# A change to a kernel

A Trainium2 kernel in raw Bass. Each change is traced through the code before it is run; then its result is given, and at the end why.

## The inputs

From the reference program:

~~~python
D_MODEL = 1024
BATCH = 1
SEQ = 1024
DEPTH = 1
ATTN_HEADS = 16
ATTN_KV_HEADS = 4
ATTN_HEAD_DIM = 64
ATTN_GROUPS = ATTN_HEADS // ATTN_KV_HEADS
ATTN_WIDTH = ATTN_HEADS * ATTN_HEAD_DIM
ATTN_KV_WIDTH = ATTN_KV_HEADS * ATTN_HEAD_DIM
WINDOW = 128
ATTN_BLOCK = 128
MLSTM_HEADS = 8
MLSTM_QK_DIM = 64
MLSTM_V_DIM = 128
MLSTM_QK_WIDTH = MLSTM_HEADS * MLSTM_QK_DIM
MLSTM_V_WIDTH = MLSTM_HEADS * MLSTM_V_DIM
MLSTM_CHUNK = 64
CONV_WIDTH = 4
FORGET_BIAS_LO = 3.0
FORGET_BIAS_HI = 6.0
M_INIT = -1e30
RMS_EPS = 1e-6
SPLIT_SIZES = (ATTN_WIDTH, ATTN_KV_WIDTH, ATTN_KV_WIDTH, ATTN_WIDTH,
               MLSTM_QK_WIDTH, MLSTM_QK_WIDTH, MLSTM_V_WIDTH, MLSTM_HEADS, MLSTM_HEADS,
               MLSTM_V_WIDTH, MLSTM_V_WIDTH, D_MODEL, D_MODEL)
SPLIT_IDX = tuple(sum(SPLIT_SIZES[:i + 1]) for i in range(len(SPLIT_SIZES) - 1))
PROJ_WIDTH = sum(SPLIT_SIZES)
F_GATE_OFFSET = sum(SPLIT_SIZES[:8])
kernel_name = 'hybrid_swa_sink_mlstm_gated_merge'
def setup_inputs(seed: int = 0) -> dict:
    key = jax.random.key(seed)
    ks = jax.random.split(key, 12)
    nrm = jax.random.normal
    x = nrm(ks[0], (BATCH, SEQ, D_MODEL), jnp.float32)
    norm_w = 1.0 + 0.02 * nrm(ks[1], (DEPTH, D_MODEL), jnp.float32)
    w_in = nrm(ks[2], (DEPTH, D_MODEL, PROJ_WIDTH), jnp.float32) * (D_MODEL ** -0.5)
    b_in = 0.01 * nrm(ks[3], (DEPTH, PROJ_WIDTH), jnp.float32)
    b_in = b_in.at[:, F_GATE_OFFSET:F_GATE_OFFSET + MLSTM_HEADS].add(
        jnp.linspace(FORGET_BIAS_LO, FORGET_BIAS_HI, MLSTM_HEADS, dtype=jnp.float32))
    attn_sinks = 0.5 * nrm(ks[4], (DEPTH, ATTN_HEADS), jnp.float32)
    conv_w = nrm(ks[5], (DEPTH, CONV_WIDTH, 2 * MLSTM_QK_WIDTH), jnp.float32) * (CONV_WIDTH ** -0.5)
    conv_b = 0.01 * nrm(ks[6], (DEPTH, 2 * MLSTM_QK_WIDTH), jnp.float32)
    mlstm_norm_w = 1.0 + 0.02 * nrm(ks[7], (DEPTH, MLSTM_V_WIDTH), jnp.float32)
    w_branch_attn = nrm(ks[8], (DEPTH, ATTN_WIDTH, D_MODEL), jnp.float32) * (ATTN_WIDTH ** -0.5)
    w_branch_mlstm = nrm(ks[9], (DEPTH, MLSTM_V_WIDTH, D_MODEL), jnp.float32) * (MLSTM_V_WIDTH ** -0.5)
    w_out = nrm(ks[10], (DEPTH, D_MODEL, D_MODEL), jnp.float32) * (D_MODEL ** -0.5)
    final_norm_w = 1.0 + 0.02 * nrm(ks[11], (D_MODEL,), jnp.float32)
    return {'x': x, 'norm_w': norm_w, 'w_in': w_in, 'b_in': b_in, 'attn_sinks': attn_sinks,
            'conv_w': conv_w, 'conv_b': conv_b, 'mlstm_norm_w': mlstm_norm_w,
            'w_branch_attn': w_branch_attn, 'w_branch_mlstm': w_branch_mlstm,
            'w_out': w_out, 'final_norm_w': final_norm_w}
def setup_inputs(seed=0):
    import zlib
    import numpy as np
    out = dict(_drawn_inputs(seed))
    spreads = {}
    factors = {'norm_w': 6.757,
     'attn_sinks': 200.0,
     'conv_b': 64.0,
     'mlstm_norm_w': 110.849,
     'final_norm_w': 22.621}
    for name, (base, spread) in spreads.items():
        noise = np.random.default_rng([zlib.crc32(name.encode()), seed]).standard_normal(out[name].shape)
        drawn = base * np.exp(spread * noise) if base else spread * noise
        out[name] = __import__('jax').numpy.asarray(drawn.astype(out[name].dtype))
    for name, factor in factors.items():
        out[name] = (out[name] * factor).astype(out[name].dtype)
    return out
~~~

## The kernel

This version passes the check below. Parts that the changes do not touch are left out, as marked.

~~~python
import concourse.bass as bass
from concourse import mybir
from contextlib import ExitStack
F32 = mybir.dt.float32
F32R = mybir.dt.float32r
BF16 = mybir.dt.bfloat16
I8 = mybir.dt.int8
ALU = mybir.AluOpType
ACT = mybir.ActivationFunctionType
AXX = mybir.AxisListType.X
ds = bass.ds
P = 128
D = 1024
T = 1024
KT = D // P
NB = T // P
HEADS, KV, HD = 16, 4, 64
GR = HEADS // KV
MH, MK, MV = 8, 64, 128
# ... lines 20 to 22 left out
BANK = 512
Q0, K0, V0, Z0 = 0, 1024, 1280, 1536
MQ0, MK0, MV0, MI0, MF0, MO0, MZ0, GA0, GM0 = 2560, 3072, 3584, 4608, 4616, 4624, 5648, 6672, 7696
R_Q, R_K, R_V, R_Z, R_MQ, R_MK, R_MV, R_O, R_MZ, R_GA, R_GM = 0, 8, 10, 12, 20, 24, 28, 36, 44, 52, 60
R_NORM, R_MNORM, R_CONVW, R_CONVB, ROWS = 68, 76, 84, 116, 124
S1, S2, S3, S4, S5 = 0, 5, 21, 37, 77
S6 = 85
TERMS = 3
MMS = 2 * KT * TERMS
# ... lines 32 to 37 left out
def later(i):
    return not (isinstance(i, int) and i == 0)
# ... lines 40 to 43 left out
def build(nc, x, norm_w, w_in, b_in, sinks, conv_w, conv_b, mnorm_w, wba, wbm, w_out, fnorm_w, out):
    ctx = ExitStack()
    with ctx:
        def sb(name, shape, dt=F32, stack=None):
            return (stack or ctx).enter_context(nc.sbuf_tensor(name, shape, dt))
        def sem(name):
            return ctx.enter_context(nc.semaphore(name))
# ... lines 51 to 55 left out
        ev = [sb(f"ev{s}", [P, T]) for s in range(2)]
        ident = sb("ident", [P, P])
        ident_b = sb("ident_b", [P, P], BF16)
        par = sb("par", [P, ROWS])
# ... lines 60 to 78 left out
        neg_max = sb("neg_max", [P, GR])
        sink_in = sb("sink_in", [P, GR])
        sink_exp = sb("sink_exp", [P, GR])
        row_sum = sb("row_sum", [P, GR])
        row_inv = sb("row_inv", [P, GR])
        tok_gate = sb("tok_gate", [P, NB, 4, 2])
# ... lines 85 to 87 left out
        den_inv = sb("den_inv", [P, NB, 2])
        def aliased(groups):
            made = []
            for g in groups:
# ... lines 92 to 119 stand in the diff
        parity_sel = pT_cur[0:MH, 1, :]
        (raw_q, raw_k, mq_pad, mk_T, v1, h_tok, gates, z_buf, tanh_buf, dmat, s_T, inter, k_w, state,
         c_heads, junk) = ml
        g_i, g_f, g_t1, g_t2, g_t3, g_t4, g_t5 = gt[:7]
        c_hi = gt[7]
        ps = ctx.enter_context(nc.psum_tensor("ps", [P, 8, BANK], F32))
        X = [4, 5, 6, 7]
        def dense_ps(t):
            return ps[:, 2 * slot(t):2 * slot(t) + 2, :].rearrange("p b n -> p (b n)")
        scr_a = nc.dram_tensor("branch_a_scratch", [KT, P, T], F32).ap()
        scr_g = nc.dram_tensor("tanh_gm_scratch", [KT, P, T], F32).ap()
# ... lines 131 to 136 left out
        tile_out = sem("tile_out")
# ... lines 138 to 147 left out
        g_log = sem("g_log")
        g_rows = sem("g_rows")
        g_exp = sem("g_exp")
        g_turned = sem("g_turned")
# ... lines 152 to 157 stand in the diff
        max_ready = sem("max_ready")
        exp_ready = sem("exp_ready")
        probs_ready = sem("probs_ready")
        probs_turned = sem("probs_turned")
        pT_ready = sem("pT_ready")
        pv_done = sem("pv_done")
        attn_ready = sem("attn_ready")
        z_tanh = sem("z_tanh")
        u_ready = sem("u_ready")
# ... lines 167 to 186 left out
        m_root = sem("m_root")
        m_h = sem("m_h")
        m_h_turned = sem("m_h_turned")
        mz_tanh = sem("mz_tanh")
# ... lines 191 to 200 stand in the diff
        mt_ready = sem("mt_ready")
        fn_in = sem("fn_in")
        x_again = [sem(f"x_again{s}") for s in range(2)]
        res_ready = sem("res_ready")
# ... lines 205 to 207 left out
        y_ready = sem("y_ready")
        y_out = [sem(f"y_out{s}") for s in range(2)]
        passed = sem("passed")
# ... lines 211 to 224 stand in the diff
            for row, src in ((R_Q, b_in[0:MI0]), (R_O, b_in[MO0:GM0 + D]), (R_NORM, norm_w),
                             (R_MNORM, mnorm_w), (R_CONVB, conv_b)):
                rows = src.shape[0] // P
                sp.dma_start(param_rows[row:row + rows, :], src.rearrange("(r n) -> r n", n=P)).then_inc(params_in, 16)
# ... lines 229 to 233 left out
            for i in range(4):
                sp.dma_start(xs[:, 2 * i:2 * i + 2, :], x_rows[:, 2 * i:2 * i + 2, :]).then_inc(x_in[i], 16)
# ... lines 236 to 238 left out
            def weights(t0, tiles):
                cols = [c if isinstance(c, int) else sp.snap(c) for _, _, c in tiles]
                need = [n if isinstance(n, int) else sp.snap(n) for n in (t0 + j - 1 for j, _, _ in tiles)]
                for (j, src, _), c, n in zip(tiles, cols, need):
                    until(sp, w_split, n)
                    sp.sem_inc(sp_passed, 1)
                    s = slot(S2 + j)
                    sp.dma_start(w_raw[:, s], src[:, :, ds(c, P)]).then_inc(w_in_sem[s], 16)
# ... lines 247 to 260 left out
                (8, w_cols, GM0 + 2 * P * p), (9, w_cols, GM0 + P + 2 * P * p)]))
            def branch_m_step(i):
                weights(S5 + 2 * i, [(0, wbm_cols, 2 * P * i), (1, wbm_cols, P + 2 * P * i)])
# ... lines 264 to 271 stand in the diff
                    if later(i):
# ... lines 273 to 285 stand in the diff
                done = [value(2 * i + j + 1) for j in range(2)]
                rows = [value(2 * i + j) for j in range(2)]
                ahead = [value(2 * i + j + 2) for j in range(2)]
# ... lines 289 to 295 stand in the diff
                    sp.dma_start(out_rows[:, ds(rows[j], 1), :].rearrange("p a n -> p (a n)"), ev[j][:])\
                        .then_inc(y_out[j], 16)
            out_step(0)
# ... lines 299 to 306 left out
        def _(pool):
# ... lines 308 to 368 left out
        def _(pe):
            def dense(t, s, lo, hi, rhs_hi=hT_hi, rhs_lo=hT_lo, gate=None):
                for m in range(lo, hi):
# ... lines 372 to 380 left out
                    mm = nc.tensor.matmul(ps[:, 2 * s + b, :], w[:, k, :], r_[:, k, b * BANK:(b + 1) * BANK],
# ... lines 382 to 387 left out
            nc.tensor.transpose(ps[:, X[3], 0:ROWS], param_rows[0:ROWS, :], ident[0:ROWS, 0:ROWS]).then_inc(params_T, 1)
            for half in range(2):
                for k in range(KT):
# ... lines 391 to 396 left out
                    for j in range(4):
                        t = 4 * half + j
                        mm = nc.tensor.transpose(ps[:, k, j * P:(j + 1) * P], xs[:, t, k * P:(k + 1) * P], ident[:])
                    mm.then_inc(x_turned, 1)
# ... lines 401 to 404 left out
            for c in range(NB):
                mm = nc.tensor.transpose(ps[:, X[c // 4], (c % 4) * P:(c % 4 + 1) * P],
                                         g_t4[:, c * P:(c + 1) * P], ident[:])
            nc.tensor.matmul(ps[:, X[2], 0:PAIRS * NB], parity_sel,
# ... lines 409 to 411 left out
            pe.wait_ge(tile_out, S2 - 1)
            for n, (buf, t) in enumerate(((ev[1], 3), (ev[0], 4))):
                until(pe, tile_out, t + 1)
                for c in range(NB):
                    mm = nc.tensor.transpose(ps[:, X[2 * n + c // 4], (c % 4) * P:(c % 4 + 1) * P],
                                             buf[:, c * P:(c + 1) * P], ident[:])
# ... lines 418 to 444 stand in the diff
                            pe.wait_ge(tile_out, t0 + 2)
                        else:
# ... lines 447 to 461 stand in the diff
                            o = ps[64 * r:64 * r + 64, X[3], 0:2 * P]
                            mm = nc.tensor.matmul(o, v_head[:, m, :], pT_cur[:, r:GR:2, :], start=True, stop=(m == 0))
# ... lines 464 to 469 stand in the diff
                dense(S3 + 1 + 2 * i, 0, 0, MMS, u_hi, u_lo, gate=u_split)
            looped(pe, KT, branch_a_step)
            def mlstm_step(p):
                t0 = S4 + 10 * p
                for j in range(4):
                    dense(t0 + j, slot(S4 + j), 0, MMS)
                done = [0]
                def more(hi):
                    lo = done[0]
                    for j in range(6):
                        a, b = max(lo, j * MMS), min(hi, (j + 1) * MMS)
                        if a < b:
                            dense(t0 + 4 + j, slot(S4 + j), a - j * MMS, b - j * MMS)
                    done[0] = hi
                def turn_v(j):
                    pe.wait_ge(tile_out, t0 + 3 + j)
                    for c in range(NB):
                        mm = nc.tensor.transpose(ps[:, X[2 * j + c // 4], (c % 4) * P:(c % 4 + 1) * P],
                                                 ev[j][:, c * P:(c + 1) * P], ident[:])
                    mm.then_inc(m_v_turned, 1)
                if later(p):
                    pe.wait_ge(u_ready, KV + p)
# ... lines 492 to 499 left out
                for c in range(NB):
# ... lines 501 to 509 left out
                    mm = nc.tensor.transpose(ps[:, X[1], 2 * P:3 * P], mk_T[:, tok], ident[:])
# ... lines 511 to 556 left out
        def _(act):
            A = nc.scalar.activation
# ... lines 559 to 561 left out
            for half in range(2):
                for j in range(4):
# ... lines 564 to 567 left out
                    ins = A(ev[0][:], xs[:, t, :], ACT.Square, accum_out=sumsq[:, t:t + 1])
# ... lines 569 to 571 left out
            for half in range(2):
                for k in range(KT):
                    act.wait_ge(x_turned, KT * half + k + 1)
                    A(hT_hi[:, k, half * BANK:(half + 1) * BANK], ps[:, k, :], ACT.Copy,
                      scale=par[:, R_NORM + k:R_NORM + k + 1]).then_inc(hT_hi_ready, 1)
            act.wait_ge(tile_done, 1)
            A(g_i[0:8, :], dense_ps(0)[0:8, :], ACT.Identity, bias=gate_bias[0:8, :])
            A(g_f[0:8, :], dense_ps(0)[32:40, :], ACT.Identity, bias=gate_bias[32:40, :]).then_inc(tile_out, 1)
# ... lines 580 to 584 left out
            A(g_t1[0:8, :], g_t1[0:8, :], ACT.Ln, bias=1.0).then_inc(g_log, 1)
            for t in (1, 2):
                act.wait_ge(tile_done, t + 1)
                for half in range(2):
                    g = 2 * (t - 1) + half
                    for r in range(2):
                        ins = A(k_dup[64 * r:64 * r + 64, g, :], dense_ps(t)[64 * half:64 * half + 64, :], ACT.Identity,
                                bias=par[64 * half:64 * half + 64, R_K + t - 1:R_K + t])
                ins.then_inc(tile_out, 1)
                if t == 1:
# ... lines 595 to 598 left out
                    A(decay[:], g_f[0:8, :].rearrange("h (c n) -> h c n", n=P)[:, :, P - 1], ACT.Exp)
                    act.drain()
                    for q in range(PAIRS):
                        ins = A(decay_rows[:, q, :], decay[:], ACT.Copy, scale=pair_mask[:, q, 0:1])
# ... lines 603 to 609 stand in the diff
                A(ev[t % 2][:], dense_ps(t), ACT.Identity, bias=par[:, R_V + t - 3:R_V + t - 2]).then_inc(tile_out, 1)
            def attention_step(g):
# ... lines 612 to 618 stand in the diff
                        act.wait_ge(u_ready, g)
                    else:
                        act.wait_ge(v_turned, 2)
# ... lines 622 to 645 stand in the diff
                z_tile(1)
            looped(act, KV, attention_step)
            act.wait_ge(u_ready, KV)
            act.wait_ge(pv_done, KV * NB)
            for k in range(KT):
                A(u_hi[:, k, :], U[:, k, :], ACT.Copy).then_inc(u_hi_ready, 1)
            def branch_a_step(i):
# ... lines 653 to 655 left out
                A(ev[0][:], dense_ps(S3), ACT.Tanh, scale=0.5, bias=par_half[:, ds(R_GA + i, 1)]).then_inc(tile_out, 1)
                act.wait_ge(tile_done, t0 + 2)
                until(act, branch_a_out, 16 * i)
                A(ev[1][:], dense_ps(S3 + 1), ACT.Copy).then_inc(tile_out, 1)
                act.wait_ge(branch_a, i + 1)
                act.dma_start(scr_a[ds(i, 1)].rearrange("a p n -> p (a n)"), ev[1][:]).then_inc(branch_a_out, 16)
            looped(act, KT, branch_a_step)
            def mlstm_step(p):
                t0 = S4 + 10 * p
                for j, (raw, row) in enumerate(((raw_q, R_MQ), (raw_k, R_MK))):
                    act.wait_ge(tile_done, t0 + 1 + j)
                    A(raw[:, 3:], dense_ps(S4 + j), ACT.Identity, bias=par[:, ds(row + p, 1)]).then_inc(tile_out, 1)
# ... lines 668 to 671 left out
                def v_tile(j):
# ... lines 673 to 677 left out
                    A(ev[j][:], dense_ps(S4 + j), ACT.Identity, bias=par[:, ds(R_MV + j + 2 * p, 1)]).then_inc(tile_out, 1)
# ... lines 679 to 714 left out
                for c in range(NB):
# ... lines 716 to 718 left out
                    for j in range(2):
                        ins = A(dmat[:, j, :], ps[:, X[0], j * P:(j + 1) * P], ACT.Exp, bias=tok_gate[:, c, 0, j:j + 1])
                    ins.then_inc(m_decay, 1)
                    if c:
                        act.wait_ge(m_state, 8 * p + c)
                        for j in range(2):
                            ins = A(inter[:, j, :], ps[:, X[3], j * (MV + 1):(j + 1) * (MV + 1)], ACT.Copy,
                                    scale=tok_gate[:, c, 1, j:j + 1])
                        ins.then_inc(m_inter, 1)
# ... lines 728 to 743 left out
            for k in range(KT):
                act.wait_ge(u_ready, KV + (k // 2) + 1)
                A(hT_hi[:, k, :], U[:, k, :], ACT.Copy).then_inc(u_hi_ready, 1)
            def branch_m_step(i):
                for j in range(2):
                    act.wait_ge(tile_done, S5 + 1 + j + 2 * i)
                    if not later(i):
                        act.wait_ge(gm_out[j], 16 * PAIRS)
                    else:
# ... lines 753 to 760 stand in the diff
            act.wait_ge(merged_ready, KT)
            act.wait_ge(tile_done, S6)
            def token_tile(n, j):
                A(mt_hi[j], merged[:, :, ds(P * n, P)], ACT.Copy).then_inc(mt_hi_ready, 1)
# ... lines 765 to 767 left out
            def out_step(i):
                for j in range(2):
                    act.wait_ge(tile_done, S6 + 1 + 2 * i + j)
                    if later(i):
                        act.wait_ge(y_out[j], 16 * i)
                    A(ev[j][:], dense_ps(S6 + j), ACT.Copy, scale=0.5).then_inc(tile_out, 1)
                    if not (isinstance(i, int) and i == NB // 2 - 1):
                        token_tile(2 * (i + 1) + j, j)
                    act.wait_ge(res_ready, 2 * i + j + 1)
                    A(squares, ev[j][:], ACT.Square, accum_out=sumsq[:, j:j + 1]).then_inc(res_sumsq, 1)
# ... lines 778 to 784 left out
        def _(dve):
            V = nc.vector
            for half in range(2):
                cols = rstd[:, 4 * half:4 * half + 4]
                dve.wait_ge(x_sumsq, half + 1)
                V.tensor_scalar(cols, sumsq[:, 4 * half:4 * half + 4], 1.0 / D, EPS, ALU.mult, ALU.add).then_inc(x_var, 1)
# ... lines 791 to 793 left out
                for j in range(4):
                    t = 4 * half + j
                    ins = V.tensor_scalar(xs[:, t, :], xs[:, t, :], rstd[:, t:t + 1], None, ALU.mult)
                ins.then_inc(x_norm, 1)
            for half in range(2):
                for k in range(KT):
                    part = slice(half * BANK, (half + 1) * BANK)
# ... lines 801 to 823 left out
            V.tensor_tensor(chunks(logf), chunks(g_t4[0:8, :]),
                            chunks(b_)[:, :, P - 1:P].to_broadcast([MH, NB, P]), ALU.add).then_inc(g_rows, 1)
            V.tensor_copy(c_hi[0:8, :], b_)
            dve.drain()
            V.tensor_tensor(c_split[32:40, :], b_, c_hi[0:8, :].bitcast(F32), ALU.subtract)
            V.tensor_copy(c_split[0:8, :], c_hi[0:8, :].bitcast(F32))
            for n in range(2):
                dve.wait_ge(v_turned, n + 1)
                for b in range(2):
                    ins = V.tensor_copy(v_tok[:, 4 * b:4 * b + 4, n * P:(n + 1) * P],
                                        ps[:, X[2 * n + b], :].rearrange("p (c n) -> p c n", n=P))
                ins.then_inc(v_ready, 1)
# ... lines 836 to 852 stand in the diff
                    dve.drain()
                    V.tensor_reduce(row_max[:], pr[:], AXX, ALU.max)
                    dve.drain()
                    sink = sink_tab[:, ds(GR * g, GR)]
                    V.scalar_tensor_tensor(row_max[:], row_max[:], HD ** -0.5, sink, ALU.mult, ALU.max)
                    dve.drain()
                    V.tensor_tensor(sink_in[:], sink, row_max[:], ALU.subtract)
                    V.tensor_scalar(neg_max[:], row_max[:], -1.0, None, ALU.mult).then_inc(max_ready, 1)
                def normalise(n):
                    pr = probs[n % 2]
                    dve.wait_ge(exp_ready, NB * g + n + 1)
                    V.tensor_tensor(row_inv[:], row_sum[:], sink_exp[:], ALU.add)
# ... lines 865 to 869 left out
                    V.tensor_tensor(pr[:], pr[:], row_inv[:].unsqueeze(2).to_broadcast([P, GR, P]), ALU.mult)\
                        .then_inc(probs_ready, 1)
                def select(n):
                    dve.wait_ge(probs_turned, NB * g + n + 1)
                    if n:
                        dve.wait_ge(pv_done, NB * g + n)
                    src = ps[:, X[2], :].rearrange("p (h n) -> p h n", n=P)
                    ins = V.tensor_tensor(pT_cur[:], src, cur_T[:].unsqueeze(1).to_broadcast([P, GR, P]), ALU.mult)
                    if n:
# ... lines 879 to 888 stand in the diff
                    V.scalar_tensor_tensor(silu_z[:, j, :], ev[j][:], 1.0, silu_z[:, j, :], ALU.add, ALU.mult)
# ... lines 890 to 900 stand in the diff
                dve.wait_ge(u_hi_ready, k + 1)
                V.tensor_tensor(u_lo[:, k, :], U[:, k, :], u_hi[:, k, :].bitcast(F32), ALU.subtract).then_inc(u_split, 1)
            def branch_a_step(i):
                dve.wait_ge(tile_out, S3 + 2 + 2 * i)
                V.scalar_tensor_tensor(ev[1][:], ev[0][:], 1.0, ev[1][:], ALU.add, ALU.mult).then_inc(branch_a, 1)
# ... lines 906 to 910 left out
            for r in range(2):
                V.memset(mq_pad[64 * (1 - r):64 * (1 - r) + 64, r, :], 0.0)
            def mlstm_step(p):
# ... lines 914 to 921 stand in the diff
                    V.tensor_scalar(c_heads[:, j, :], c_split[:], head_col[:, ds(2 * p + j, 1)], None, ALU.mult)
                dve.drain()
                V.tensor_scalar(tok_gate[:, :, 1, :], tok_gate[:, :, 1, :], 0.5 * MK ** -0.5, None, ALU.mult)
                V.tensor_scalar(pair_norm[:], pair_norm[:], 0.25, None, ALU.mult).then_inc(m_tabs, 1)
                for j, (raw, dst) in enumerate(((raw_q, z_buf), (raw_k, mk_T))):
                    dve.wait_ge(tile_out, t0 + 1 + j)
                    tap = lambda n: par[:, ds(R_CONVW + 8 * n + 4 * j + p, 1)]
                    V.tensor_scalar(dst[:], raw[:, 3:T + 3], tap(3), par[:, ds(R_CONVB + 4 * j + p, 1)], ALU.mult, ALU.add)
                    for n in range(3):
                        dve.drain()
                        ins = V.scalar_tensor_tensor(dst[:], raw[:, n:T + n], tap(n), dst[:], ALU.mult, ALU.add)
                    ins.then_inc(m_conv, 1)
                    dve.wait_ge(m_tanh, 2 * p + j + 1)
                    if j == 0:
                        for r in range(2):
                            rows = slice(64 * r, 64 * r + 64)
                            ins = V.scalar_tensor_tensor(mq_pad[rows, r, :], tanh_buf[rows, :], 1.0, z_buf[rows, :],
                                                         ALU.add, ALU.mult)
                    else:
                        ins = V.scalar_tensor_tensor(mk_T[:], tanh_buf[:], 1.0, mk_T[:], ALU.add, ALU.mult)
                    ins.then_inc(m_qk, 1)
                for j in range(2):
                    dve.wait_ge(m_v_turned, 2 * p + j + 1)
                    for b in range(2):
                        ins = V.tensor_copy(v1[:, 4 * b:4 * b + 4, j, 0:MV],
                                            ps[:, X[2 * j + b], :].rearrange("p (c n) -> p c n", n=P))
                    ins.then_inc(m_v_ready, 1)
# ... lines 949 to 954 left out
                for c in range(NB):
# ... lines 956 to 959 left out
                    for j in range(2):
                        ins = V.tensor_scalar(k_w[:, j, :], ps[:, X[1], 2 * P + MK * j:2 * P + MK * (j + 1)],
# ... lines 962 to 970 left out
                    else:
# ... lines 972 to 974 left out
                        V.tensor_tensor(h_c, num, inter[:].rearrange("p j n -> p (j n)"), ALU.add).then_inc(m_state, 1)
# ... lines 976 to 986 left out
                V.tensor_scalar(rstd[:], sumsq[:], 1.0 / MV, EPS, ALU.mult, ALU.add).then_inc(m_var, 1)
# ... lines 988 to 993 left out
                V.tensor_tensor(hv, hv, rstd[:].unsqueeze(2).to_broadcast([P, 2 * NB, MV]), ALU.mult).then_inc(m_h, 1)
                dve.wait_ge(m_h_turned, p + 1)
                for j in range(2):
                    for b in range(2):
                        part = slice(b * BANK, (b + 1) * BANK)
                        ins = V.scalar_tensor_tensor(U[:, ds(j + 2 * p, 1), part].rearrange("p a n -> p (a n)"),
                                                     ps[:, X[2 * j + b], :], pair_norm[:, j:j + 1], gates[:, j, part],
                                                     ALU.mult, ALU.mult)
                ins.then_inc(u_ready, 1)
            looped(dve, PAIRS, mlstm_step)
            dve.drain()
# ... lines 1005 to 1016 stand in the diff
                    row = ds(2 * i + j, 1)
                    dve.wait_ge(wo_hi_ready, 2 * i + j + 1)
                    V.tensor_tensor(wo_lo[:, row, :], wo_raw[:, row, :], wo_hi[:, row, :].bitcast(F32), ALU.subtract)\
                        .then_inc(wo_split, 1)
            looped(dve, KT // 2, branch_m_step)
            def token_tile(n, j):
                dve.wait_ge(mt_hi_ready, n + 1)
                V.tensor_tensor(mt_lo[j], merged[:, :, ds(P * n, P)], mt_hi[j].bitcast(F32), ALU.subtract).then_inc(mt_ready, 1)
            token_tile(0, 0)
            token_tile(1, 1)
            dve.wait_ge(fn_in, 16)
            def out_step(i):
# ... lines 1029 to 1035 stand in the diff
                    dve.wait_ge(res_sumsq, 2 * i + j + 1)
                    V.tensor_scalar(r, sumsq[:, j:j + 1], 1.0 / D, EPS, ALU.mult, ALU.add).then_inc(res_var, 1)
                    dve.wait_ge(res_root, 2 * i + j + 1)
                    V.reciprocal(r, r)
                    dve.drain()
                    V.scalar_tensor_tensor(ev[j][:], ev[j][:], r, fnw, ALU.mult, ALU.mult).then_inc(y_ready, 1)
# ... lines 1042 to 1045 left out
def kernel(x, norm_w, w_in, b_in, attn_sinks, conv_w, conv_b, mlstm_norm_w, w_branch_attn, w_branch_mlstm,
           w_out, final_norm_w):
# ... lines 1048 to 1050 left out
    ins = {"x": x[0], "norm_w": norm_w[0], "w_in": w_in[0], "b_in": b_in[0], "attn_sinks": attn_sinks[0],
# ... lines 1052 to 1064 left out
~~~

## The check

Each version is built for the chip and then run in the instruction-level simulator with its race detector on. The run must end, and the outputs must be finite and agree with the reference within bounds. A version can fail by a data race, a semaphore race, a deadlock, NaN or inf, wrong values, a read of memory that it has not written, or a refusal by the build. The simulator fills memory that was never written with NaN and refuses most reads of bytes that still belong to an earlier tile.

## Change 1, to the kernel above

~~~diff
--- before.py
+++ after.py
@@ -92,28 +92,28 @@
                 with ExitStack() as st:
                     made.append([sb(*a, stack=st) for a in g])
             return made
-        (gate_T, c_split), (th_gm,) = aliased([
-            [("gate_T", [P, NB, P]), ("c_split", [40, T])],
-            [("th_gm", [P, 2, T])]])
-        ctx.enter_context(nc.sbuf_tensor("hold_gates", [P, 2, T], F32))
+        (gate_T, c_split), (th0,) = aliased([
+            [("gate_T", [P, NB, 4, MH]), ("c_split", [40, T])],
+            [("th0", [P, T])]])
+        ctx.enter_context(nc.sbuf_tensor("hold_gates", [P, 5, 2 * P], F32))
         (xs,), gt, (U,), (wo_hi,) = aliased([
             [("xs", [P, NB, T])],
             [(f"gt{i}", [P, T]) for i in range(7)] + [("gt_r", [P, T], F32R)],
             [("U", [P, KT, T])],
             [("wo_hi", [P, KT, T], F32R)]])
         ctx.enter_context(nc.sbuf_tensor("hold_u", [P, KT, T], F32))
-        att, (u_hi, u_lo), ml, (merged, wo_lo), (_, wo_raw) = aliased([
-            [("k_dup", [P, KV, T]), ("v_tok", [P, NB, KV * HD]), ("k_pad", [P, 2, T]), ("v_head", [P, NB, HD]),
-             ("q_T", [P, 2, T]), ("attn_T", [P, 2, T]), ("silu_z", [P, 2, T]),
+        att, (u_hi, u_lo), ml, (merged, wo_lo, th1), (_, wo_raw) = aliased([
+            [("k_dup", [P, KV, T]), ("v_tok", [P, NB, KV * HD]), ("k_hi", [P, T], F32R), ("k_lo", [P, T], F32R), ("v_head", [P, NB, HD]),
+             ("q_split", [P, GR, T], F32R), ("silu_z", [P, 2, T]),
              ("probs0", [P, GR, P]), ("probs1", [P, GR, P]), ("pT_cur", [P, GR, P]), ("pT_prev", [P, GR, P])],
             [("u_hi", [P, KT, T], F32R), ("u_lo", [P, KT, T], F32R)],
             [("raw_q", [P, T + 3]), ("raw_k", [P, T + 3]), ("mq_pad", [P, 2, T]), ("mk_T", [P, T]),
              ("v1", [P, NB, 2, MV + 1]), ("h_tok", [P, NB, 2, MV + 1]), ("gates", [P, 2, T]), ("z_buf", [P, T]),
              ("tanh_buf", [P, T]), ("dmat", [P, 2, P]), ("s_T", [P, 2, P]), ("inter", [P, 2, MV + 1]),
              ("k_w", [P, 2, MK]), ("state", [P, MV + 1]), ("c_heads", [40, 2, T], F32R), ("junk", [P, MV])],
-            [("merged", [P, KT, T]), ("wo_lo", [P, KT, T], F32R)],
+            [("merged", [P, KT, T]), ("wo_lo", [P, KT, T], F32R), ("th1", [P, T])],
             [("under_merged", [P, KT, T]), ("wo_raw", [P, KT, T])]])
-        k_dup, v_tok, k_pad, v_head, q_T, attn_T, silu_z, probs0, probs1, pT_cur, pT_prev = att
+        k_dup, v_tok, k_hi, k_lo, v_head, q_split, silu_z, probs0, probs1, pT_cur, pT_prev = att
         probs = [probs0, probs1]
         param_rows = pT_prev[:, 0, :]
         ones8 = pT_cur[0:MH, 0, :]
@@ -152,6 +152,8 @@
         g_ready = sem("g_ready")
         v_turned = sem("v_turned")
         v_ready = sem("v_ready")
+        q_hi_ready = sem("q_hi_ready")
+        q_split_ready = sem("q_split_ready")
         kv_head_ready = sem("kv_head_ready")
         scores_done = sem("scores_done")
         cur_copied = sem("cur_copied")
@@ -191,10 +193,10 @@
         mz_used = sem("mz_used")
         gm_ready = sem("gm_ready")
         gm_out = [sem(f"gm_out{s}") for s in range(2)]
-        wo_in = sem("wo_in")
+        wo_in = [sem(f"wo_in{s}") for s in range(2)]
         wo_hi_ready = sem("wo_hi_ready")
         wo_split = sem("wo_split")
-        merged_in = sem("merged_in")
+        merged_in = [sem(f"merged_in{s}") for s in range(2)]
         th_in = [sem(f"th_in{s}") for s in range(2)]
         merged_ready = sem("merged_ready")
         mt_hi_ready = sem("mt_hi_ready")
@@ -211,14 +213,16 @@
         sp_passed = sem("sp_passed")
         mt_hi = [hT_hi[:, s, :].rearrange("p (k n) -> p k n", k=KT) for s in range(2)]
         mt_lo = [hT_lo[:, s, :].rearrange("p (k n) -> p k n", k=KT) for s in range(2)]
-        x_tile = th_gm
+        th_gm = [th0, th1]
         fnw = w_raw[:, 0].rearrange("p k n -> p (k n)")
         squares = w_raw[:, 1].rearrange("p k n -> p (k n)")
+        both_blocks = ps[:, X[0]:X[1] + 1, :].rearrange("p b (h w n) -> p (b h) w n", h=2, w=2)
         block = ctx.enter_context(nc.Block())
         w_cols = w_in.rearrange("(k p) n -> p k n", p=P)
         wba_cols = wba.rearrange("(k p) n -> p k n", p=P)
         wbm_cols = wbm.rearrange("(k p) n -> p k n", p=P)
         x_rows = x.rearrange("(t p) d -> p t d", p=P)
+        wo_rows = w_out.rearrange("(k p) n -> p k n", p=P)
         out_rows = out.rearrange("(t p) d -> p t d", p=P)
         @block.sync
         def _(sp):
@@ -264,8 +268,6 @@
                 if not later(i):
                     sp.wait_ge(u_split, KT + 1)
                     sp.wait_ge(branch_a_out, 16 * KT)
-                    sp.dma_start(merged[:], scr_a.rearrange("k p n -> p k n")).then_inc(merged_in, 16)
-                    sp.dma_start(wo_raw[:], w_out.rearrange("(k p) n -> p k n", p=P)).then_inc(wo_in, 16)
                 rows = [2 * i + j if isinstance(i, int) else sp.snap(2 * i + j) for j in range(2)]
                 used = [2 * i + j - 1 if isinstance(i, int) else sp.snap(2 * i + j - 1) for j in range(2)]
                 for j in range(2):
@@ -273,13 +275,16 @@
                         sp.wait_ge(merged_ready, used[j])
                     else:
                         sp.wait_ge(gm_out[j], 16 * PAIRS)
-                    sp.dma_start(th_gm[:, j, :], scr_g[ds(rows[j], 1)].rearrange("a p n -> p (a n)")).then_inc(th_in[j], 16)
+                    sp.dma_start(th_gm[j][:], scr_g[ds(rows[j], 1)].rearrange("a p n -> p (a n)")).then_inc(th_in[j], 16)
+                    row = ds(rows[j], 1)
+                    sp.dma_start(merged[:, row, :], scr_a[row].rearrange("a p n -> p a n")).then_inc(merged_in[j], 16)
+                    sp.dma_start(wo_raw[:, row, :], wo_rows[:, row, :]).then_inc(wo_in[j], 16)
             looped(sp, KT // 2, branch_m_step)
             sp.wait_ge(w_split, S6)
             sp.dma_start(fnw, fnorm_w.partition_broadcast(P)).then_inc(fn_in, 16)
             sp.wait_ge(merged_ready, KT)
             for j in range(2):
-                sp.dma_start(x_tile[:, j, :], x_rows[:, j, :]).then_inc(x_again[j], 16)
+                sp.dma_start(th_gm[j][:], x_rows[:, j, :]).then_inc(x_again[j], 16)
             def out_step(i):
                 last = isinstance(i, int) and i == NB // 2 - 1
                 value = lambda v: v if isinstance(v, int) else sp.snap(v)
@@ -289,7 +294,7 @@
                 if not last:
                     for j in range(2):
                         sp.wait_ge(res_ready, done[j])
-                        sp.dma_start(x_tile[:, j, :], x_rows[:, ds(ahead[j], 1), :].rearrange("p a n -> p (a n)"))\
+                        sp.dma_start(th_gm[j][:], x_rows[:, ds(ahead[j], 1), :].rearrange("p a n -> p (a n)"))\
                             .then_inc(x_again[j], 16)
                 for j in range(2):
                     sp.wait_ge(y_ready, done[j])
@@ -418,27 +423,27 @@
                 mm.then_inc(v_turned, 1)
             pe.wait_ge(v_ready, 2)
             def scores(n):
-                for b, at in ((0, n), (1, n - 1)):
-                    if at < 0:
-                        continue
-                    for j in range(2):
-                        mm = nc.tensor.matmul(ps[:, X[b], 2 * j * P:2 * (j + 1) * P], q_T[:, j, n * P:(n + 1) * P],
-                                              k_pad[:, :, at * P:(at + 1) * P], start=True, stop=True)
+                first = max(n - 1, 0)
+                for h in range(GR):
+                    o = ps[:, X[h // 2], (h % 2) * 2 * P + (P if n == 0 else 0):(h % 2 + 1) * 2 * P]
+                    for part in (k_hi, k_lo):
+                        mm = nc.tensor.matmul(o, q_split[:, h, n * P:(n + 1) * P], part[:, first * P:(n + 1) * P],
+                                              start=(part is k_hi), stop=(part is k_lo))
                 return mm
             def attention_step(g):
                 t0 = S2 + 4 * g
                 dense(t0, 1, 0, MMS)
                 dense(t0 + 1, 0, 0, MMS)
                 done = [0]
-                def z_tiles(n):
-                    hi = 2 * MMS * (n + 1) // (NB + 1)
+                def z_tiles(hi):
                     lo = done[0]
                     for j in range(2):
                         a, b = max(lo, j * MMS), min(hi, (j + 1) * MMS)
                         if a < b:
                             dense(t0 + 2 + j, 1 - j, a - j * MMS, b - j * MMS)
                     done[0] = hi
-                for n in range(NB + 1):
+                z_tiles(lead)
+                for n in range(NB + 2):
                     if n < NB:
                         if n == 0:
                             pe.wait_ge(kv_head_ready, g + 1)
@@ -447,15 +452,9 @@
                             pe.wait_ge(cur_copied, NB * g + n)
                             pe.wait_ge(max_ready, NB * g + n)
                         scores(n).then_inc(scores_done, 1)
-                    if n >= 1:
-                        pe.wait_ge(probs_ready, NB * g + n)
-                        for h in range(GR):
-                            mm = nc.tensor.transpose(ps[:, X[2], h * P:(h + 1) * P], probs[(n - 1) % 2][:, h, :], ident[:])
-                        mm.then_inc(probs_turned, 1)
-                    z_tiles(n)
-                    if n >= 1:
-                        m = n - 1
-                        pe.wait_ge(pT_ready, NB * g + n)
+                    if n >= 2:
+                        m = n - 2
+                        pe.wait_ge(pT_ready, NB * g + m + 1)
                         if m >= 1:
                             pe.wait_ge(attn_ready, NB * g + m)
                         for r in range(2):
@@ -464,6 +463,14 @@
                             if m:
                                 mm = nc.tensor.matmul(o, v_head[:, m - 1, :], pT_prev[:, r:GR:2, :], start=False, stop=True)
                         mm.then_inc(pv_done, 1)
+                    if 1 <= n <= NB:
+                        pe.wait_ge(probs_ready, NB * g + n)
+                        for h in range(GR):
+                            mm = nc.tensor.transpose(ps[:, X[2], h * P:(h + 1) * P], probs[(n - 1) % 2][:, h, :], ident[:])
+                        mm.then_inc(probs_turned, 1)
+                    if n <= NB:
+                        z_tiles(lead + (2 * MMS - lead) * (n + 1) // (NB + 1))
+            lead = 16
             looped(pe, KV, attention_step)
             def branch_a_step(i):
                 dense(S3 + 2 * i, 1, 0, MMS)
@@ -603,7 +610,9 @@
                     ins.then_inc(g_exp, 1)
             act.wait_ge(g_turned, 1)
             for b in range(2):
-                A(gate_T[:, 4 * b:4 * b + 4, :].rearrange("p c n -> p (c n)"), ps[:, X[b], :], ACT.Copy)
+                for c in range(4):
+                    A(gate_T[:, 4 * b + c], ps[:, X[b], c * P:(c + 1) * P].rearrange("p (q h) -> p q h", h=32)[:, :, 0:MH],
+                      ACT.Copy)
             A(decay_tab[:].rearrange("p a b -> p (a b)"), ps[:, X[2], 0:PAIRS * NB], ACT.Copy).then_inc(g_ready, 1)
             for t in (3, 4):
                 act.wait_ge(tile_done, t + 1)
@@ -612,7 +621,12 @@
                 t0 = S2 + 4 * g
                 for j in range(2):
                     act.wait_ge(tile_done, t0 + 1 + j)
-                    A(q_T[:, j, :], dense_ps(S2 + j), ACT.Identity, bias=par[:, ds(R_Q + j + 2 * g, 1)]).then_inc(tile_out, 1)
+                    for r in range(2):
+                        rows = slice(64 * r, 64 * r + 64)
+                        A(q_split[0:64, 2 * j + r, :], dense_ps(S2 + j)[rows, :], ACT.Identity,
+                          bias=par[rows, ds(R_Q + j + 2 * g, 1)]).then_inc(q_hi_ready, 1)
+                    act.wait_ge(q_split_ready, GR * g + 2 * j + 2)
+                    act.sem_inc(tile_out, 1)
                 def z_tile(j):
                     act.wait_ge(tile_done, t0 + 3 + j)
                     if later(g):
@@ -622,24 +636,22 @@
                     A(silu_z[:, j, :], dense_ps(S2 + j), ACT.Identity, bias=par[:, ds(R_Z + j + 2 * g, 1)]).then_inc(tile_out, 1)
                     act.drain()
                     A(ev[j][:], silu_z[:, j, :], ACT.Tanh, scale=0.5).then_inc(z_tanh, 1)
-                for n in range(NB + 1):
+                for n in range(NB + 2):
                     if n < NB:
                         pr = probs[n % 2]
                         act.wait_ge(scores_done, NB * g + n + 1)
                         if n >= 2:
                             act.wait_ge(probs_turned, NB * g + n - 1)
-                        A(pr[:].rearrange("p h n -> p (h n)"), ps[:, X[0], :], ACT.Copy).then_inc(cur_copied, 1)
+                        A(pr[:], both_blocks[:, :, 1, :], ACT.Copy).then_inc(cur_copied, 1)
                         act.wait_ge(max_ready, NB * g + n + 1)
                         for h in range(GR):
                             A(pr[:, h, :], pr[:, h, :], ACT.Exp, scale=HD ** -0.5, bias=neg_max[:, h:h + 1],
                               accum_out=row_sum[:, h:h + 1])
                         A(sink_exp[:], sink_in[:], ACT.Exp).then_inc(exp_ready, 1)
-                    if n >= 1:
-                        m = n - 1
-                        act.wait_ge(pv_done, NB * g + n)
-                        if m == 0 and later(g):
-                            act.wait_ge(u_ready, g)
-                        A(attn_T[:, :, m * P:(m + 1) * P], ps[:, X[3], 0:2 * P].rearrange("p (j n) -> p j n", j=2),
+                    if n >= 2:
+                        m = n - 2
+                        act.wait_ge(pv_done, NB * g + m + 1)
+                        A(U[:, ds(2 * g, 2), m * P:(m + 1) * P], ps[:, X[3], 0:2 * P].rearrange("p (j n) -> p j n", j=2),
                           ACT.Copy).then_inc(attn_ready, 1)
                     if n == 5:
                         z_tile(0)
@@ -753,8 +765,8 @@
                         act.wait_ge(merged_ready, 2 * i + j - 1)
                     A(ev[j][:], dense_ps(S5 + j), ACT.Copy).then_inc(tile_out, 1)
                     if not later(i) and j == 0:
-                        act.wait_ge(wo_in, 16)
                         act.wait_ge(u_split, 2 * KT)
+                    act.wait_ge(wo_in[j], 16 * (i + 1))
                     row = ds(2 * i + j, 1)
                     A(wo_hi[:, row, :], wo_raw[:, row, :], ACT.Copy).then_inc(wo_hi_ready, 1)
             looped(act, KT // 2, branch_m_step)
@@ -836,17 +848,24 @@
             def attention_step(g):
                 dve.drain()
                 until(dve, pv_done, NB * g)
-                for r in range(2):
-                    V.tensor_copy(k_pad[64 * r:64 * r + 64, r, :],
-                                  k_dup[64 * r:64 * r + 64, ds(g, 1), :].rearrange("p a n -> p (a n)"))
+                k_g = k_dup[:, ds(g, 1), :].rearrange("p a n -> p (a n)")
+                V.tensor_copy(k_hi[:], k_g)
+                dve.drain()
+                V.tensor_tensor(k_lo[:], k_g, k_hi[:].bitcast(F32), ALU.subtract)
                 V.tensor_copy(v_head[:], v_tok[:, :, ds(HD * g, HD)]).then_inc(kv_head_ready, 1)
+                for h in range(GR):
+                    j, r = divmod(h, 2)
+                    rows = slice(64 * r, 64 * r + 64)
+                    dve.wait_ge(q_hi_ready, GR * g + h + 1)
+                    V.scalar_tensor_tensor(q_split[64:128, h, :], dense_ps(S2 + j)[rows, :], par[rows, ds(R_Q + j + 2 * g, 1)],
+                                           q_split[0:64, h, :].bitcast(F32), ALU.add, ALU.subtract).then_inc(q_split_ready, 1)
                 def combine(n):
                     pr = probs[n % 2]
                     dve.wait_ge(cur_copied, NB * g + n + 1)
                     dve.sem_inc(passed, 1)
                     if n:
                         V.copy_predicated(pr[:], from_prev[:].unsqueeze(1).to_broadcast([P, GR, P]),
-                                          ps[:, X[1], :].rearrange("p (h n) -> p h n", n=P))
+                                          both_blocks[:, :, 0, :])
                     else:
                         V.copy_predicated(pr[:], from_prev[:].unsqueeze(1).to_broadcast([P, GR, P]),
                                           neg_col[:].unsqueeze(1).to_broadcast([P, GR, P]))
@@ -879,10 +898,11 @@
                         ins = V.tensor_tensor(pT_prev[:], src, prev_T[:].unsqueeze(1).to_broadcast([P, GR, P]), ALU.mult)
                     ins.then_inc(pT_ready, 1)
                 for n in range(NB + 1):
+                    if n < NB:
+                        combine(n)
                     if n >= 1:
                         select(n - 1)
                     if n < NB:
-                        combine(n)
                         normalise(n)
                 for j in range(2):
                     dve.wait_ge(z_tanh, 2 * g + j + 1)
@@ -890,11 +910,9 @@
                 dve.drain()
                 dve.wait_ge(attn_ready, NB * (g + 1))
                 for j in range(2):
-                    ins = V.tensor_tensor(U[:, ds(j + 2 * g, 1), :].rearrange("p a n -> p (a n)"), attn_T[:, j, :],
-                                          silu_z[:, j, :], ALU.mult)
+                    u_j = U[:, ds(j + 2 * g, 1), :].rearrange("p a n -> p (a n)")
+                    ins = V.tensor_tensor(u_j, u_j, silu_z[:, j, :], ALU.mult)
                 ins.then_inc(u_ready, 1)
-            for r in range(2):
-                V.memset(k_pad[64 * (1 - r):64 * (1 - r) + 64, r, :], 0.0)
             looped(dve, KV, attention_step)
             dve.drain()
             for k in range(KT):
@@ -914,8 +932,7 @@
                 t0 = S4 + 10 * p
                 dve.drain()
                 dve.wait_ge(tile_out, t0 + 1)
-                gate_v = gate_T[:].rearrange("p c (q h) -> p c q h", h=32)
-                V.tensor_copy(tok_gate[:], gate_v[:, :, :, ds(2 * p, 2)])
+                V.tensor_copy(tok_gate[:], gate_T[:, :, :, ds(2 * p, 2)])
                 V.tensor_copy(pair_decay[:], decay_tab[:, ds(p, 1), :].rearrange("p a c -> p (a c)"))
                 V.tensor_copy(pair_norm[:], par[:, ds(R_MNORM + 2 * p, 2)])
                 for j in range(2):
@@ -1005,12 +1022,12 @@
             for k in range(KT):
                 dve.wait_ge(u_hi_ready, KT + k + 1)
                 V.tensor_tensor(hT_lo[:, k, :], U[:, k, :], hT_hi[:, k, :].bitcast(F32), ALU.subtract).then_inc(u_split, 1)
-            dve.wait_ge(merged_in, 16)
             def branch_m_step(i):
                 for j in range(2):
                     dve.wait_ge(th_in[j], 16 * (i + 1))
+                    dve.wait_ge(merged_in[j], 16 * (i + 1))
                     dve.wait_ge(tile_out, S5 + 1 + 2 * i + j)
-                    V.scalar_tensor_tensor(ev[j][:], th_gm[:, j, :], 1.0, ev[j][:], ALU.add, ALU.mult)
+                    V.scalar_tensor_tensor(ev[j][:], th_gm[j][:], 1.0, ev[j][:], ALU.add, ALU.mult)
                     dve.drain()
                     row = merged[:, ds(2 * i + j, 1), :].rearrange("p a n -> p (a n)")
                     V.tensor_tensor(row, row, ev[j][:], ALU.add).then_inc(merged_ready, 1)
@@ -1029,7 +1046,7 @@
                 for j in range(2):
                     dve.wait_ge(x_again[j], 16 * (i + 1))
                     dve.wait_ge(tile_out, S6 + 1 + 2 * i + j)
-                    V.tensor_tensor(ev[j][:], ev[j][:], x_tile[:, j, :], ALU.add).then_inc(res_ready, 1)
+                    V.tensor_tensor(ev[j][:], ev[j][:], th_gm[j][:], ALU.add).then_inc(res_ready, 1)
                     if not (isinstance(i, int) and i == NB // 2 - 1):
                         token_tile(2 * (i + 1) + j, j)
                     r = rstd[:, j:j + 1]
~~~

### Trace

1. Hunks, in order.
 - Aliased regions: gate_T shrinks to [P,8,4,8]; th_gm is split into th0 and th1; k_pad, q_T and attn_T give way to k_hi, k_lo and q_split.
 - Semaphores: adds q_hi_ready and q_split_ready; wo_in and merged_in become pairs.
 - Views: adds both_blocks over banks X[0] and X[1], and wo_rows.
 - SP: merged and wo_raw are loaded row by row; th_gm[j] replaces x_tile.
 - PE: scores uses 256-column fp32r matmuls; P·V runs two trips behind the scores; z work starts with `lead`.
 - ACT: gate_T is compacted; the q high half is written in two row groups; the attention result goes into U.
 - DVE: k and q splits are added, combine is moved before select, U is multiplied in place, merged_in is waited per row.

2. Space. The gates group was 4096+4096 bytes and becomes 1024+4096 = 5120, covered by `hold_gates` at 5*256*4 = 5120. That saves 3072. The last region's peak was att: 16384+8192+8192+2048+16384+8192+8192 = 67584. It is now merged+wo_lo+th1 = 69632, 2048 more. The net is 1024 less. No refusal for space.

3. Do the scores address the right columns? Head h uses bank X[h//2], columns (h%2)*256 onwards. At n=0 only the upper 128 columns are written from `part[:, 0:128]`. At n=4, 256 columns come from blocks 3 and 4. both_blocks gives w=0 previous, w=1 current, matching. Each head's k_hi and k_lo pair finishes before the next head's start flag clears the bank's bits, so no open group is lost. Contraction is q_hi on partitions 0-63 and q_lo on 64-127 against duplicated k. The arithmetic is right.

4. PE reuse of X[0] and X[1]: `pe.wait_ge(cur_copied, NB * g + n)` and `pe.wait_ge(max_ready, NB * g + n)` follow both readers of block n-1. ACT's and DVE's reads of these banks are ordered by cur_copied. Closed.

5. Pipeline trips. PE trip 1: scores(1), transposes of block 0. Trip 2: scores(2), P·V(0) after pT_ready 1, transposes of block 1. DVE trip 2: combine(2), select(1), normalise(2). select(1) needs probs_turned 2, which PE issues in trip 2 after pT_ready 1 from select(0). No cycle. X[2] is overwritten only after P·V's pT_ready wait. Trip 9 does P·V(7) alone. combine(n) overwrites neg_max only after cur_copied n, which ACT issues after the exponentials of n-1. z_tile(0) at n=5 needs 48 matmuls; 16+80*4//9 = 51 by trip 3. No deadlock.

6. tile_out by `act.sem_inc`. It follows `act.wait_ge(q_split_ready, GR * g + 2 * j + 2)`, so both DVE reads of dense_ps and both ACT writes have completed. The PSUM slot is not released early. ACT's second row group (64-127) can overlap DVE's first (0-63), but these are different quadrants, which the Trainium skill's PSUM page reports as collision-free.

7. Is the new DVE operand set legal? The instruction is `V.scalar_tensor_tensor(q_split[64:128, h, :], dense_ps(S2 + j)[rows, :], par[rows, ...], q_split[0:64, h, :].bitcast(F32), ALU.add, ALU.subtract)`.
 - h=0: rows = 0:64. par starts at partition 0, q_split input at 0. Equal.
 - h=1: r=1, rows = 64:128. par, an SBUF [64,1] pointer scalar, starts at partition 64; the in1 tensor in SBUF starts at 0. They differ.
 The Trainium skill's VectorE page says the compiler back end compares start partitions of the SBUF inputs of scalar_tensor_tensor, pointer scalar included, and refuses a difference with NCC_IBIR297. The stated exemption is a pointer scalar in PSUM; par is an SBUF tensor by `par = sb("par", ...)`. in0 being in PSUM leaves two SBUF inputs, in1 and the scalar. The same holds for h=3. The other DVE instructions in print keep their SBUF inputs aligned, for instance mq_pad's `tanh_buf[rows]` with `z_buf[rows]`. This one is refused.

8. U as ACT's destination. At g=0 U[:,0:2] lies over gt0 and gt1. ACT writes after attention's P·V, which depends on DVE having left its gate code, and PE's g_t4 transposes come earlier in its order. The removed `act.wait_ge(u_ready, g)` guarded attn_T, which is gone; each g has its own U rows. Closed.

9. Row-wise loads. merged_in[j] at trip i+1 is issued after merged_ready 2i+j+1, which DVE gives after waiting merged_in[j] at 16*(i+1). That pair is ordered. wo_in[j] is not the same: merged_ready 2i+j+1 depends on th_in, merged_in and tile_out, and ACT raises tile_out before `act.wait_ge(wo_in[j], 16 * (i + 1))`. With i=0, j=0: SP may issue the second wo_in[0] load on merged_ready 1 while the first is unfinished. The wait for 16 could then be filled by increments of both loads, a semaphore race the Trainium skill's DMA page warns of for two loads sharing one semaphore. This is a second fault, reached only if the program gets as far as simulation.

10. th1 at offset 65536 overlays the end of ml. SP passes `sp.wait_ge(u_split, KT + 1)` first, after DVE has finished all pairs. x reloads into th_gm[j] wait for merged_ready KT. wo_hi over U keeps u_split 2*KT. Closed.

11. Weighing. The misaligned pointer scalar at h=1 is fixed in the instruction and is met at the build, on every schedule. The wo_in overlap comes later, in the simulator. The forecast is a refusal by the build, with a semaphore race next should the build let the operand through.

Verdict before the run: the build refuses it (chance of passing: 7 in 100).

### Result

The version failed with a semaphore race.

~~~text
SemaphoreRace: SP (I-356) increments semaphore 170:wo_in0 from 16 to 32 and is not ordered after Activation (I-4890)'s wait for it >= 16, which can be met by SP (I-309) (incremented it to 16) and also by this update: on hardware the wait may pass after either.
~~~

## Trying a fix

Step 9 found this fault: the semaphore is its `wo_in[0]`; SP (I-309) is the first load, SP (I-356) the second, and Activation (I-4890) the wait for 16. A repair must order each reload behind that wait; `wo_hi_ready` does so, for both slots.

~~~diff
--- before.py
+++ after.py
@@ -274,4 +274,5 @@
                     if later(i):
                         sp.wait_ge(merged_ready, used[j])
+                        sp.wait_ge(wo_hi_ready, used[j])
                     else:
                         sp.wait_ge(gm_out[j], 16 * PAIRS)
~~~

At trip i, `used[j]` is 2i+j-1, exactly the `wo_hi_ready` count after ACT converts slot j's previous row, so its `wo_in[j]` wait has passed. That conversion needs only loads SP issued earlier, so no new cycle appears. No space is added. The run reached the simulator, so step 7's refusal did not occur. The remaining risk is a later fault in the output stage or wrong values. Chance of passing: 88 in 100.

The patched version passed the check.

The run confirms that the added wait, with `merged_ready` kept, removes the race; the patched version was not run on a chip. It cures the fault, since `wo_hi_ready` rises after ACT's wait, and `merged_ready` still protects `th_gm[j]`. Placed above all three loads, the new wait also holds back `th_gm[j]` and `merged`, which do not need it; that potential overlap is given up. Directly before the `wo_raw` load would serve too. The sentence that a repair must order each reload behind ACT's wait is too strict: a wait by SP for `wo_in[j]` at `16 * i` before the reload would order it after the counted increments, which is also safe, and the reload goes to another row of `wo_raw`. That form was not run.

## Why change 1 failed

An increment that a `>=` wait did not count is safe if it is ordered after that wait or after the increments counted; the message states the failing case. Before the change one whole load fed the semaphore, so no later increment existed. A chip could be harmed: the Trainium skill's DMA page reports stale reads when two DMAs in flight share one semaphore, so ACT could convert a row before it has all landed. Not run on a chip.

The trace in hindsight. Step 9 found the exact fault, with the right lines and counts. Step 7, and its ranking in step 11, went wrong: "This one is refused." The Trainium skill's VectorE page does say that the compiler back end refuses a `scalar_tensor_tensor` whose SBUF inputs, pointer scalar included, start on different partitions, and `par[rows, ...]` with `q_split[0:64, h, :]` differ at h=1. The version nevertheless reached the simulator, and the patched version keeps that instruction and passed. The page's refusal did not appear in this check; that the check's build applies that back-end test was assumed, and what a chip does with the instruction was not run.

Step 9's finding needed only printed waits, and should have led the forecast.

To carry over. When one whole load is split into per-row loads that share a semaphore, check that each reissue is ordered after the consumer's wait on that same semaphore or after the increments which that wait counted. A wait on a sibling consumer of another buffer need not give either.
